# A change to a kernel

A Trainium2 kernel in Tile. Each change is traced through the code before it is run; then its result is given, and at the end why.

## The inputs

From the reference program:

~~~python
D_MODEL = 2048
BATCH = 1
SEQ = 256
DEPTH = 2
N_MIXERS = 2
N_RET_LAYERS = (DEPTH + 1) // 2
N_POOL_LAYERS = DEPTH // 2
EPS = 1e-6
N_RET_HEADS = 8
RET_QK_DIM = D_MODEL
RET_V_DIM = 2 * D_MODEL
RET_HEAD_QK = RET_QK_DIM // N_RET_HEADS
RET_HEAD_V = RET_V_DIM // N_RET_HEADS
RET_GATE_DIM = RET_V_DIM
RET_IN_COLS = 2 * RET_QK_DIM + RET_V_DIM + RET_GATE_DIM
RET_CHUNK = 128
ROPE_BASE = 10000.0
POOL_WIDTH = 2 * D_MODEL
POOL_WINDOWS = (2, 4, 8, 16)
POOL_GROUPS = len(POOL_WINDOWS)
POOL_GROUP_DIM = POOL_WIDTH // POOL_GROUPS
kernel_name = "hybrid_retention_pooling_gated"
_drawn_inputs = setup_inputs
def setup_inputs(seed: int = 0) -> dict:
    key = jax.random.key(seed)
    ks = jax.random.split(key, 13)
    f32 = jnp.float32
    nr, npl = N_RET_LAYERS, N_POOL_LAYERS
    return {
        "x": jax.random.normal(ks[0], (BATCH, SEQ, D_MODEL), f32),
        "ret_norm": 1.0 + 0.05 * jax.random.normal(ks[1], (nr, D_MODEL), f32),
        "ret_w_in": jax.random.normal(ks[2], (nr, D_MODEL, RET_IN_COLS), f32) * D_MODEL ** -0.5,
        "ret_gn": 1.0 + 0.05 * jax.random.normal(ks[3], (nr, RET_V_DIM), f32),
        "ret_w_out": jax.random.normal(ks[4], (nr, RET_V_DIM, D_MODEL), f32) * RET_V_DIM ** -0.5,
        "pool_norm": 1.0 + 0.05 * jax.random.normal(ks[5], (npl, D_MODEL), f32),
        "pool_w_in": jax.random.normal(ks[6], (npl, D_MODEL, 2 * POOL_WIDTH), f32) * D_MODEL ** -0.5,
        "pool_w_grp": jax.random.normal(ks[7], (npl, POOL_GROUPS, POOL_GROUP_DIM, POOL_GROUP_DIM), f32) * POOL_GROUP_DIM ** -0.5,
        "pool_b_grp": 0.01 * jax.random.normal(ks[8], (npl, POOL_GROUPS, POOL_GROUP_DIM), f32),
        "pool_scale": 1.0 + 0.1 * jax.random.normal(ks[9], (npl, POOL_WIDTH), f32),
        "pool_w_out": jax.random.normal(ks[10], (npl, POOL_WIDTH, D_MODEL), f32) * POOL_WIDTH ** -0.5,
        "final_norm": 1.0 + 0.05 * jax.random.normal(ks[11], (D_MODEL,), f32),
    }
def setup_inputs(seed=0):
    import zlib
    import numpy as np
    out = dict(_drawn_inputs(seed))
    spreads = {}
    factors = {'pool_b_grp': 8.0}
    for name, (base, spread) in spreads.items():
        noise = np.random.default_rng([zlib.crc32(name.encode()), seed]).standard_normal(out[name].shape)
        drawn = base * np.exp(spread * noise) if base else spread * noise
        out[name] = __import__('jax').numpy.asarray(drawn.astype(out[name].dtype))
    for name, factor in factors.items():
        out[name] = (out[name] * factor).astype(out[name].dtype)
    return out
~~~

## The kernel

This version passes the check below.

~~~python
from contextlib import ExitStack
import concourse.bass as bass
import concourse.tile as tile
from concourse import mybir
from concourse._compat import with_exitstack
F32 = mybir.dt.float32
F32R = mybir.dt.float32r
I32 = mybir.dt.int32
AF = mybir.ActivationFunctionType
ALU = mybir.AluOpType
P = 128
D = 2048
S = 256
KT = D // P
NH = 8
DV = 512
VT = 2 * D // P
WINDOWS = (2, 4, 8, 16)
NG = len(WINDOWS)
GT = VT // NG
PAD = 8
EPS = 1e-6
UNIT = 2048
HALF = UNIT // 2
ORDER = "CCCCSCSCSCSCSCSC"
NS = ORDER.count("S")
CLASSIC = ((0, 0), (0, 1), (1, 0), (2, 0), (3, 0), (1, 1), (2, 1), (4, 0), (3, 1), (4, 1))
FIRST = (16, 12)
SUMS = ("p1", "p5", "p6", "p7", "c11", "c21", "c12", "c22")
HEAD_ORDER = ("vvvvzzzz",) + ("vvvSzSzz",) * (NH - 1)
HEAD_BANKS = {"c11": 0, "c21": 1, "c12": 2, "c22": 3, "p6": 4, "p1": 5, "p5": 6, "p7": 7}
def strassen_blocks(first, j):
    k = first + 4 * (j // 2) + j % 2
    return k, k + 2
def classic_blocks(first):
    return [k4 for k4 in range(VT // 4) if not first <= 4 * k4 < first + 2 * NS]
@with_exitstack
def kernel_body(
    ctx: ExitStack,
    tc: tile.TileContext,
    xT: bass.AP,
    xN: bass.AP,
    ret_in: bass.AP,
    ret_out: bass.AP,
    pool_in: bass.AP,
    pool_grp: bass.AP,
    pool_out: bass.AP,
    vecs: bass.AP,
    g_last: bass.AP,
    rope: bass.AP,
    masks: bass.AP,
    icnt: bass.AP,
    ident: bass.AP,
    out: bass.AP,
):
    nc = tc.nc
    const = ctx.enter_context(tc.tile_pool(name="const", bufs=1))
    wpool = ctx.enter_context(tc.tile_pool(name="wpool", bufs=3))
    act = ctx.enter_context(tc.tile_pool(name="act", bufs=1))
    ev = ctx.enter_context(tc.tile_pool(name="ev", bufs=2))
    psum = ctx.enter_context(tc.tile_pool(name="psum", bufs=1, space=bass.MemoryType.PSUM))
    turns = 0
    def bank(i, name):
        return psum.tile([P, 512], F32, tag=f"b{i}", name=name)
    def next_bank(name):
        nonlocal turns
        turns += 1
        return bank((turns - 1) % 3, name)
    def split(hi, lo, src):
        nc.scalar.copy(hi, src)
        nc.vector.tensor_tensor(out=lo, in0=src, in1=hi.bitcast(F32), op=ALU.subtract)
    def split_scaled(hi, lo, src, scale):
        nc.scalar.activation(hi, src, AF.Identity, scale=scale)
        nc.vector.scalar_tensor_tensor(
            out=lo, in0=src, scalar=scale, in1=hi.bitcast(F32), op0=ALU.mult, op1=ALU.subtract
        )
    def load(src):
        raw = wpool.tile([P, UNIT], F32, tag="raw", name="raw", bufs=3)
        nc.sync.dma_start(out=raw, in_=src)
        return raw
    def pair_of(src, n):
        w = wpool.tile([P, 2, HALF], F32R, tag="w", name="w", bufs=5)
        hi, lo = w[:, 0, :n], w[:, 1, :n]
        split(hi, lo, src)
        return hi, lo
    def weights(src):
        raw = load(src)
        return [pair_of(raw[:, i * HALF : (i + 1) * HALF], HALF) for i in range(2)]
    def stationary(acc, blocks, moving):
        n = len(blocks)
        for k, (hi, lo) in enumerate(blocks):
            nc.tensor.matmul(acc, hi, moving[:, k], start=(k == 0), stop=False)
            nc.tensor.matmul(acc[:, :S], lo, moving[:, k, 0], start=False, stop=(k == n - 1))
    def blocks_of(halves, n=8):
        return [(hi[:, j * P : (j + 1) * P], lo[:, j * P : (j + 1) * P]) for hi, lo in halves for j in range(n)]
    def joined(dst, acc):
        t = ev.tile([P, S], F32, tag="hl", name="hl", bufs=2)
        nc.scalar.copy(t, acc[:, S:])
        nc.vector.tensor_tensor(out=dst, in0=acc[:, :S], in1=t, op=ALU.add)
    def column_sums(sums):
        sp = ev.tile([P, 2, S], F32R, tag="sp", name="sp", bufs=1)
        split(sp[:, 0], sp[:, 1], sums)
        tot = bank(3, "tot")
        nc.tensor.matmul(tot[:, :S], ones, sp[:, 0], start=True, stop=False)
        nc.tensor.matmul(tot[:, :S], ones, sp[:, 1], start=False, stop=True)
        return tot[:, :S]
    def rsqrt(dst, a):
        n = a.shape[-1]
        t = ev.tile([P, n], F32, tag=f"rs_t{n}", name="rs_t", bufs=1)
        nc.vector.tensor_scalar(
            out=t.bitcast(I32), in0=a.bitcast(I32), scalar1=1, scalar2=None, op0=ALU.logical_shift_right
        )
        nc.vector.tensor_scalar(
            out=dst.bitcast(I32), in0=t.bitcast(I32), scalar1=-1.0, scalar2=float(0x5F3759DF),
            op0=ALU.mult, op1=ALU.add,
        )
        newton(dst, a, 3)
    def newton(dst, a, steps):
        n = a.shape[-1]
        t = ev.tile([P, n], F32, tag=f"rs_t{n}", name="rs_t", bufs=1)
        if n == 1:
            nc.vector.tensor_scalar(out=a, in0=a, scalar1=-0.5, scalar2=None, op0=ALU.mult)
        for _ in range(steps):
            if n == 1:
                nc.vector.tensor_scalar(out=t, in0=dst, scalar1=dst, scalar2=a, op0=ALU.mult, op1=ALU.mult)
                nc.vector.tensor_scalar(out=dst, in0=t, scalar1=1.5, scalar2=dst, op0=ALU.add, op1=ALU.mult)
                continue
            nc.vector.tensor_tensor(out=t, in0=dst, in1=dst, op=ALU.mult)
            nc.vector.scalar_tensor_tensor(out=t, in0=t, scalar=-0.5, in1=a, op0=ALU.mult, op1=ALU.mult)
            nc.vector.scalar_tensor_tensor(out=dst, in0=t, scalar=1.5, in1=dst, op0=ALU.add, op1=ALU.mult)
    def rms(dst, src, scale):
        a = ev.tile([P, S], F32, tag="rs_a", name="rs_a", bufs=1)
        nc.vector.tensor_scalar(out=a, in0=src, scalar1=scale, scalar2=EPS, op0=ALU.mult, op1=ALU.add)
        rsqrt(dst, a)
    def wide(ap, n):
        return ap[:, None, :].broadcast_to([P, n, S])
    class Sum:
        def __init__(self, i, name, n):
            self.tile, self.n, self.done = bank(i, name), n, 0
        def add(self, a_hi, a_lo, w_hi, w_lo):
            for a, w in ((a_hi, w_hi), (a_hi, w_lo), (a_lo, w_hi)):
                nc.tensor.matmul(self.tile, a, w, start=(self.done == 0), stop=(self.done == self.n - 1))
                self.done += 1
    def forms_at(blocks):
        return blocks.rearrange("p k a s -> p (k a s)").rearrange("p (i f l t) -> p i f l t", f=4, l=2, t=P)
    def sides(A, first, i, a, s, forms):
        blocks = A[:, first + 4 * i : first + 4 * i + 4]
        nc.vector.tensor_tensor(out=a, in0=blocks[:, :, 0].bitcast(F32), in1=blocks[:, :, 1].bitcast(F32), op=ALU.add)
        a11, a21, a12, a22 = a[:, :2, :P], a[:, :2, P:], a[:, 2:, :P], a[:, 2:, P:]
        def put(form, src):
            split(forms[:, :, form, 0], forms[:, :, form, 1], src)
        nc.vector.tensor_tensor(out=s, in0=a21, in1=a22, op=ALU.subtract)
        put(0, s)
        nc.vector.tensor_tensor(out=a21, in0=a11, in1=a21, op=ALU.subtract)
        put(2, a21)
        nc.vector.tensor_tensor(out=s, in0=s, in1=a11, op=ALU.subtract)
        put(1, s)
        nc.vector.tensor_tensor(out=s, in0=s, in1=a12, op=ALU.add)
        put(3, s)
    def strassen_unit(raw, s, blocks, forms, sums):
        b = raw.rearrange("p (m f) -> p m f", m=4)
        nc.vector.tensor_tensor(out=s[0], in0=b[:, 1:3], in1=b[:, None, 0].broadcast_to([P, 2, 512]), op=ALU.add)
        b_hi, b_lo = pair_of(raw[:, 512:1536], 1024)
        nc.vector.tensor_tensor(out=s[1][:, 0], in0=s[0][:, 0], in1=b[:, 2], op=ALU.add)
        nc.vector.tensor_tensor(out=s[1][:, 1], in0=s[1][:, 0], in1=b[:, 3], op=ALU.add)
        b21 = pair_of(raw[:, 1536:], 512)
        t_pairs = [pair_of(x.rearrange("p m f -> p (m f)"), 1024) for x in s]
        def cut(pair, i):
            return pair[0][:, i * 512 : (i + 1) * 512], pair[1][:, i * 512 : (i + 1) * 512]
        s1, s2, s3, s4 = ((forms[:, m, 0], forms[:, m, 1]) for m in range(4))
        a11, a12, a22 = blocks
        sums["p1"].add(*a11, *cut((b_hi, b_lo), 0))
        sums["c12"].add(*s4, *cut((b_hi, b_lo), 1))
        sums["c11"].add(*a12, *b21)
        sums["p5"].add(*s1, *cut(t_pairs[0], 0))
        sums["p7"].add(*s3, *cut(t_pairs[0], 1))
        sums["p6"].add(*s2, *cut(t_pairs[1], 0))
        sums["c21"].add(*a22, *cut(t_pairs[1], 1))
    vec = const.tile([P, 128], F32, name="vec")
    nc.sync.dma_start(out=vec, in_=vecs)
    g_ret, g_pool = vec[:, 0:16], vec[:, 16:32]
    gn, b_grp, scl = vec[:, 32:64], vec[:, 64:96], vec[:, 96:128]
    ones_f = const.tile([P, P], F32, name="ones_f")
    nc.gpsimd.memset(ones_f, 1.0)
    ones = const.tile([P, P], F32R, name="ones")
    nc.scalar.copy(ones, ones_f)
    hs = act.tile([P, KT, 2, S], F32R, tag="hs", name="hs")
    with tc.tile_pool(name="rt", bufs=1) as rt:
        cold = bank(0, "cold")
        for _ in range(13):
            nc.tensor.matmul(cold[:, :P], ones_f, ones_f, start=True, stop=True)
        xin = act.tile([P, KT * S + 4 * UNIT], F32, tag="os", name="xin")
        raw4 = xin[:, KT * S :].rearrange("p (u f) -> p u f", u=4)
        xin = xin[:, : KT * S].rearrange("p (k s) -> p k s", s=S)
        qk = rt.tile([P, 4, S], F32, tag="qk", name="qk")
        accs = [bank(4 + c, "acc") for c in range(4)]
        for u in range(4):
            raw = raw4[:, u]
            queue = nc.scalar if u == 0 else nc.sync
            queue.dma_start(out=xin[:, 4 * u : 4 * u + 4], in_=xT[:, 4 * u : 4 * u + 4])
            for i in range(2 if u == 0 else 1):
                ws = slice(i * HALF, (i + 1) * HALF) if u == 0 else slice(0, UNIT)
                nc.sync.dma_start(out=raw[:, ws], in_=ret_in[u][:, ws])
            for i in range(2):
                w = wpool.tile([P, 2, HALF], F32R, tag="w", name="w", bufs=5)
                hi, lo = w[:, 0], w[:, 1]
                for j in range(2):
                    k = 4 * u + 2 * i + j
                    split_scaled(hs[:, k, 0], hs[:, k, 1], xin[:, k], g_ret[:, k : k + 1])
                    if u == 0 and i == 0:
                        ws = slice(j * 512, (j + 1) * 512)
                        split(hi[:, ws], lo[:, ws], raw[:, ws])
                if u or i:
                    split(hi, lo, raw[:, i * HALF : (i + 1) * HALF])
                for j in range(2):
                    k = 4 * u + 2 * i + j
                    for c in range(4):
                        b = slice((4 * j + c) * P, (4 * j + c + 1) * P)
                        nc.tensor.matmul(accs[c], hi[:, b], hs[:, k], start=(k == 0), stop=False)
                        nc.tensor.matmul(accs[c][:, :S], lo[:, b], hs[:, k, 0], start=False, stop=(k == KT - 1))
        late = rt.tile([P, 1], F32, name="late")
        tc.keep_in_program_order(nc.gpsimd.tensor_copy(out=late, in_=hs[:, 11, 1, :1].bitcast(F32)))
        idt = const.tile([P, P], F32, name="idt")
        tc.keep_in_program_order(nc.gpsimd.dma_start(out=idt, in_=ident))
        rp = rt.tile([P, 2, S], F32, name="rp")
        tc.keep_in_program_order(nc.gpsimd.dma_start(out=rp, in_=rope))
        for c in range(4):
            joined(qk[:, c], accs[c])
        for i in range(4):
            part = xin[:, 4 * i : 4 * i + 4]
            nc.scalar.activation(part, part, AF.Square)
        for n in (8, 4, 2):
            nc.vector.tensor_tensor(out=xin[:, :n], in0=xin[:, :n], in1=xin[:, n : 2 * n], op=ALU.add)
        ssq = ev.tile([P, S], F32, tag="ssq", name="ssq", bufs=1)
        nc.vector.tensor_tensor(out=ssq, in0=xin[:, 0], in1=xin[:, 1], op=ALU.add)
        rs = rt.tile([P, S], F32, name="rs")
        rms(rs, column_sums(ssq), 1.0 / D)
        rpr = rt.tile([P, 2, S], F32, name="rpr")
        nc.vector.tensor_tensor(out=rpr, in0=rp, in1=wide(rs, 2), op=ALU.mult)
        rst = bank(2, "rst")
        rsn = rt.tile([P, 2], F32, name="rsn")
        for t in range(2):
            nc.tensor.transpose(rst[:, t * P : (t + 1) * P], rs[:, t * P : (t + 1) * P], idt)
            nc.vector.tensor_copy(rsn[:, t : t + 1], rst[:, t * P : t * P + 1])
        os = act.tile([P, VT, 2, S], F32R, tag="os", name="os")
        unit = 4
        forms = forms_at(os[:, VT - 4 :])
        def tokens(k, t):
            ts = slice(t * P, (t + 1) * P)
            return hs[:, k, 0, ts], hs[:, k, 1, ts]
        for h in range(NH):
            if h:
                qk = rt.tile([P, 4, S], F32, tag="qk", name="qk")
            for c in range(4 if h else 0):
                blocks = blocks_of(weights(ret_in[unit]))
                unit += 1
                acc = bank(4 + c, "acc")
                stationary(acc, blocks, hs)
                joined(qk[:, c], acc)
            qs = rt.tile([P, 4, 2, S], F32R, tag="qs", name="qs")
            tcos = rt.tile([P, 2, 2, S], F32, tag="tcos", name="tcos")
            tsin = rt.tile([P, 2, 2, S], F32, tag="tsin", name="tsin")
            nc.vector.tensor_tensor(out=tcos.rearrange("p a b s -> p (a b) s"), in0=qk, in1=wide(rpr[:, 0], 4), op=ALU.mult)
            nc.vector.tensor_tensor(out=tsin.rearrange("p a b s -> p (a b) s"), in0=qk, in1=wide(rpr[:, 1], 4), op=ALU.mult)
            qr = qk.rearrange("p (a b) s -> p a b s", a=2)
            nc.vector.tensor_tensor(out=qr[:, :, 0], in0=tcos[:, :, 0], in1=tsin[:, :, 1], op=ALU.subtract)
            nc.vector.tensor_tensor(out=qr[:, :, 1], in0=tsin[:, :, 0], in1=tcos[:, :, 1], op=ALU.add)
            split(qs[:, :, 0], qs[:, :, 1], qk)
            mk = rt.tile([P, S + P], F32, tag="mk", name="mk", bufs=2)
            tc.keep_in_program_order(nc.gpsimd.dma_start(out=mk, in_=masks[h]))
            sc = bank(4, "sc").rearrange("p (m s) -> p m s", s=S)
            n = 0
            for a in range(2):
                for p, q in ((0, 0), (0, 1), (1, 0)):
                    nc.tensor.matmul(sc[:, 0], qs[:, 2 + a, p, :P], qs[:, a, q], start=(n == 0), stop=(n == 5))
                    n += 1
            n = 0
            for a in range(2):
                for p in range(2):
                    nc.tensor.matmul(sc[:, 1], qs[:, 2 + a, p, P:], qs[:, a, :, P:], start=(n == 0), stop=(n == 3))
                    n += 1
            sm = rt.tile([P, S + P], F32, tag="sm", name="sm")
            nc.scalar.copy(sm[:, S:], sc[:, 1, P:])
            nc.vector.tensor_tensor(out=sm[:, S:], in0=sc[:, 1, :P], in1=sm[:, S:], op=ALU.add)
            nc.vector.tensor_tensor(out=sm[:, :S], in0=sc[:, 0], in1=mk[:, :S], op=ALU.mult)
            nc.vector.tensor_tensor(out=sm[:, S:], in0=sm[:, S:], in1=mk[:, S:], op=ALU.mult)
            ss = rt.tile([P, 2, S + P], F32R, tag="ss", name="ss")
            split(ss[:, 0], ss[:, 1], sm)
            order = HEAD_ORDER[h]
            strassen, plain = order.count("S"), {"v": 2 * order.count("S"), "z": 2 * order.count("S")}
            sums = {}
            for name, i in HEAD_BANKS.items():
                n = 3 * strassen * (name != "c22") + 12 * order.count("v") * (name[0] == "c")
                if n:
                    sums[name] = Sum(i, name, n)
            vt = rt.tile([P, 2, DV], F32, tag="vt", name="vt")
            gz = rt.tile([P, 2, DV], F32, tag="gz", name="gz")
            done = 0
            for kind in order:
                unit += 1
                if kind == "S":
                    s = [rt.tile([P, 2, 512], F32, tag=tag, name=tag[:2]) for tag in ("tcos", "tsin")]
                    k1, k2 = strassen_blocks(0, done)
                    strassen_unit(
                        load(ret_in[unit - 1]), s, (tokens(k1, 0), tokens(k2, 0), tokens(k2, 1)), forms[:, done], sums
                    )
                    done += 1
                    if done == strassen:
                        nc.scalar.copy(vt[:, 0], sums["p1"].tile)
                        nc.vector.tensor_tensor(out=vt[:, 1], in0=sums["p6"].tile, in1=vt[:, 0], op=ALU.add)
                        nc.vector.tensor_tensor(out=gz[:, 0], in0=sums["p5"].tile, in1=vt[:, 1], op=ALU.subtract)
                        nc.vector.tensor_tensor(out=vt[:, 1], in0=sums["p7"].tile, in1=vt[:, 1], op=ALU.add)
                        nc.vector.tensor_tensor(out=gz[:, 1], in0=sums["p5"].tile, in1=vt[:, 1], op=ALU.subtract)
                    continue
                halves = weights(ret_in[unit - 1])
                for i, (hi, lo) in enumerate(halves):
                    for j in range(2):
                        for t in range(2):
                            ws = slice(j * 512, (j + 1) * 512)
                            sums[f"c{t + 1}{1 + 'vz'.index(kind)}"].add(*tokens(plain[kind], t), hi[:, ws], lo[:, ws])
                        plain[kind] += 1
            vs = rt.tile([P, 2, 2, DV], F32R, tag="vs", name="vs")
            for t in range(2):
                v, src = vt[:, t], sums[f"c{t + 1}1"].tile
                if strassen:
                    nc.vector.tensor_tensor(out=v, in0=src, in1=v, op=ALU.add)
                    src = v
                vm = rt.tile([P, 1], F32, tag="vm", name="vm", bufs=2)
                nc.scalar.activation(v, src, AF.Identity, scale=rsn[:, t : t + 1], accum_out=vm)
                nc.vector.tensor_scalar(out=vm, in0=vm, scalar1=-1.0 / DV, scalar2=None, op0=ALU.mult)
                nc.scalar.activation(vs[:, t, 0], v, AF.Identity, bias=vm)
                nc.vector.scalar_tensor_tensor(
                    out=vs[:, t, 1], in0=v, scalar=vm, in1=vs[:, t, 0].bitcast(F32), op0=ALU.add, op1=ALU.subtract
                )
            po = [bank(t, "po") for t in range(2)]
            parts = [[(0, slice(0, P))], [(0, slice(P, S)), (1, slice(S, S + P))]]
            var = rt.tile([P, 2], F32, tag="var", name="var")
            ors = rt.tile([P, 2], F32, tag="ors", name="ors")
            for t in range(2):
                n = 3 * len(parts[t])
                for keys, queries in parts[t]:
                    for p, q in ((0, 0), (0, 1), (1, 0)):
                        first, last = n == 3 * len(parts[t]), n == 1
                        nc.tensor.matmul(po[t], ss[:, p, queries], vs[:, keys, q], start=first, stop=last)
                        n -= 1
                sq = rt.tile([P, DV], F32, tag="tsin", name="osq")
                nc.scalar.activation(sq, po[t], AF.Square, accum_out=var[:, t : t + 1])
            nc.vector.tensor_scalar(out=var, in0=var, scalar1=1.0 / DV, scalar2=EPS, op0=ALU.mult, op1=ALU.add)
            rsqrt(ors, var)
            if h == 0:
                a = rt.tile([P, 4, S], F32, tag="tcos", name="a")
                x = rt.tile([P, 2, P], F32, tag="tsin", name="x")
                sides(hs, 0, 0, a, x, forms)
            og = rt.tile([P, 2, DV], F32, tag="tcos", name="og")
            for t in range(2):
                g, src = gz[:, t], sums[f"c{t + 1}2"].tile
                if strassen:
                    nc.vector.tensor_tensor(out=g, in0=src, in1=g, op=ALU.add)
                    src = g
                nc.scalar.activation(g, src, AF.Silu, scale=rsn[:, t : t + 1])
                nc.vector.scalar_tensor_tensor(
                    out=og[:, t], in0=po[t], scalar=ors[:, t : t + 1], in1=g, op0=ALU.mult, op1=ALU.mult
                )
            for i in range(2):
                turned = bank(2 + i, "turned")
                for j in range(2):
                    for t in range(2):
                        nc.tensor.transpose(
                            turned[:, j * S + t * P : j * S + (t + 1) * P], og[:, t, (2 * i + j) * P : (2 * i + j + 1) * P], idt
                        )
                for j in range(2):
                    e = 4 * h + 2 * i + j
                    split_scaled(os[:, e, 0], os[:, e, 1], turned[:, j * S : (j + 1) * S], gn[:, e : e + 1])
    def way_out(A, src, first, forms, tmp, work, y, after, ends=False):
        def blk(k, t):
            ts = slice(t * P, (t + 1) * P)
            return A[:, k, 0, ts], A[:, k, 1, ts]
        for p in range(2):
            plain = len(CLASSIC) // 2 * 12
            sums = {}
            for i, name in enumerate(SUMS):
                n = 0 if name == "c22" else 3 * NS
                sums[name] = Sum(i, name, n + (plain if name[0] == "c" else 0))
            out_of = {(t, c): sums[f"c{t + 1}{c + 1}"] for t in range(2) for c in range(2)}
            classic, strassen, held = iter(CLASSIC), 0, []
            fours = classic_blocks(first)
            def add(t, c, op, in1):
                o = y(t, 2 * p + c)
                nc.vector.tensor_tensor(out=o, in0=o, in1=in1, op=op)
            def rows(unit, t):
                (k4, c), halves = unit
                for i, (hi, lo) in enumerate(halves):
                    for j in range(2):
                        ws = slice(j * 512, (j + 1) * 512)
                        out_of[t, c].add(*blk(4 * fours[k4] + 2 * i + j, t), hi[:, ws], lo[:, ws])
            for n, kind in enumerate(ORDER):
                unit = src[p * len(ORDER) + n]
                if kind == "C":
                    u = (next(classic), weights(unit))
                    if ends and p == 1 and n >= len(ORDER) - 2:
                        held.append(u)
                    else:
                        rows(u, 0)
                        rows(u, 1)
                    if p == 0 and n in (1, 3, 5):
                        a = tmp[:, : 4 * S].rearrange("p (k s) -> p k s", s=S)
                        sides(A, first, n // 2, a, tmp[:, 4 * S : 4 * S + 2 * P].rearrange("p (k s) -> p k s", s=P), forms[n // 2])
                    if not ends and n == 5:
                        for c in (2 * p, 2 * p + 1):
                            tc.keep_in_program_order(nc.gpsimd.dma_start(out=y(None, c), in_=xN[:, :, c * 512 : (c + 1) * 512]))
                    continue
                raw = load(unit)
                s = [work.tile([P, 2, 512], F32, tag=f"s{i}", name=f"s{i}") for i in range(2)]
                k1, k2 = strassen_blocks(first, strassen)
                strassen_unit(raw, s, (blk(k1, 0), blk(k2, 0), blk(k2, 1)), forms[strassen // 2][:, strassen % 2], sums)
                strassen += 1
                if strassen == NS:
                    u = tmp[:, 4 * S + 2 * P :]
                    nc.scalar.copy(u, sums["p1"].tile)
                    add(0, 0, ALU.add, sums["c11"].tile)
                    add(0, 0, ALU.add, u)
                    after(0, 2 * p)
                    nc.vector.tensor_tensor(out=u, in0=u, in1=sums["p6"].tile, op=ALU.add)
                    add(0, 1, ALU.subtract, u)
                    add(1, 0, ALU.add, sums["c21"].tile)
                    nc.vector.tensor_tensor(out=u, in0=u, in1=sums["p7"].tile, op=ALU.add)
                    add(1, 0, ALU.add, u)
                    after(1, 2 * p)
                    add(0, 1, ALU.add, sums["p5"].tile)
                    add(1, 1, ALU.add, sums["p5"].tile)
                    add(1, 1, ALU.subtract, u)
            if held:
                with tc.manual_schedule(engines={mybir.EngineType.PE}):
                    for t in range(2):
                        for u in held:
                            rows(u, t)
            for t in range(2):
                add(t, 1, ALU.add, out_of[t, 1].tile)
                after(t, 2 * p + 1)
    with tc.tile_pool(name="pl", bufs=1) as pl:
        xn = pl.tile([P, 2, D], F32, name="xn")
        part2 = pl.tile([P, 2, 4], F32, name="part2")
        def stream(t, c):
            cs = slice(c * 512, (c + 1) * 512)
            return xn[:, :, cs] if t is None else xn[:, t, cs]
        with tc.tile_pool(name="work1", bufs=1) as work:
            tmp = pl.tile([P, 4 * S + 2 * P + 512], F32, tag="gz", name="tmp")
            forms = pl.tile([P, 4, 4, 2, P], F32R, tag="ms", name="forms")
            hs2 = act.tile([P, KT, 2, S], F32R, tag="hs", name="hs2")
            forms = [forms[:, :2], forms[:, 2:], forms_at(hs2[:, 8:12])]
            def turn(t, c):
                y = stream(t, c)
                sq = ev.tile([P, 512], F32, tag="sq", name="sqy", bufs=1)
                nc.scalar.activation(sq, y, AF.Square, accum_out=part2[:, t, c : c + 1])
                if t == 0:
                    return
                for i in range(2):
                    turned = bank(((0, 1), (2, 3))[c % 2][i], "turned")
                    for j in range(2):
                        n = 4 * c + 2 * i + j
                        for t in range(2):
                            nc.tensor.transpose(
                                turned[:, j * S + t * P : j * S + (t + 1) * P], xn[:, t, n * P : (n + 1) * P], idt
                            )
                    for j in range(2):
                        n = 4 * c + 2 * i + j
                        split_scaled(hs2[:, n, 0], hs2[:, n, 1], turned[:, j * S : (j + 1) * S], g_pool[:, n : n + 1])
            way_out(os, ret_out, FIRST[0], forms, tmp, work, stream, turn)
        second = ctx.enter_context(ExitStack())
        px = second.enter_context(tc.tile_pool(name="px", bufs=1))
        rs = pl.tile([P, S], F32, name="rs2")
        def spread_norm():
            a2 = pl.tile([P, 2], F32, name="a2")
            nc.vector.tensor_reduce(out=a2, in_=part2, op=ALU.add, axis=mybir.AxisListType.X)
            nc.vector.tensor_scalar(out=a2, in0=a2, scalar1=1.0 / D, scalar2=EPS, op0=ALU.mult, op1=ALU.add)
            r2 = pl.tile([P, 2], F32, name="r2")
            rsqrt(r2, a2)
            spread = ev.tile([P, S], F32, tag="ssq", name="spread", bufs=1)
            for t in range(2):
                nc.vector.tensor_scalar(
                    out=spread[:, t * P : (t + 1) * P], in0=idt, scalar1=r2[:, t : t + 1], scalar2=None, op0=ALU.mult
                )
            nc.scalar.copy(rs, column_sums(spread))
        gs = act.tile([P, VT, 2, S], F32R, tag="os", name="gs")
        ubuf = []
        for i in range(3):
            u = px.tile([P, PAD + S], F32, name=f"u{i}")
            nc.vector.memset(u[:, :PAD], 0.0)
            ubuf.append(u)
        wbuf = []
        for i in range(2):
            w = px.tile([P, PAD + S], F32, name=f"w{i}")
            nc.vector.memset(w[:, :PAD], 0.0)
            wbuf.append(w)
        for g, win in enumerate(WINDOWS):
            ms = pl.tile([P, GT, 2, S], F32R, tag="ms", name="ms")
            ic = px.tile([P, S], F32, tag="ic", name="ic")
            tc.keep_in_program_order(nc.gpsimd.dma_start(out=ic, in_=icnt[:, g]))
            for c in range(GT):
                blocks = blocks_of(weights(pool_in[2 * GT * g + c]))
                acc = next_bank("acc")
                stationary(acc, blocks, hs2)
                if g == c == 0:
                    spread_norm()
                u = ubuf[c % 3]
                joined(u[:, PAD:], acc)
                nc.vector.tensor_tensor(out=u[:, PAD:], in0=u[:, PAD:], in1=rs, op=ALU.mult)
                src, step, b = u, 1, 0
                while step < win:
                    dst = wbuf[b]
                    nc.vector.tensor_tensor(
                        out=dst[:, PAD:], in0=src[:, PAD:], in1=src[:, PAD - step : PAD - step + S], op=ALU.add
                    )
                    src, step, b = dst, 2 * step, 1 - b
                mx = px.tile([P, S], F32, tag="mx", name="mx")
                nc.vector.tensor_tensor(out=mx, in0=src[:, PAD:], in1=ic, op=ALU.mult)
                nc.vector.tensor_tensor(out=mx, in0=mx, in1=u[:, PAD:], op=ALU.subtract)
                split(ms[:, c, 0], ms[:, c, 1], mx)
            gz = pl.tile([P, GT, S], F32, tag="gz", name="gz2")
            for c in range(GT):
                blocks = blocks_of(weights(pool_in[2 * GT * g + GT + c]))
                acc = next_bank("acc")
                stationary(acc, blocks, hs2)
                joined(gz[:, c], acc)
                nc.vector.tensor_tensor(out=gz[:, c], in0=gz[:, c], in1=rs, op=ALU.mult)
                nc.scalar.activation(gz[:, c], gz[:, c], AF.Silu)
            for c in range(GT // 2):
                halves = weights(pool_grp[GT // 2 * g + c])
                for i in range(2):
                    e = GT * g + 2 * c + i
                    acc = next_bank("acc")
                    stationary(acc, blocks_of(halves[i : i + 1]), ms)
                    t = ev.tile([P, S], F32, tag="hl", name="hl", bufs=2)
                    nc.scalar.copy(t, acc[:, S:])
                    m = px.tile([P, S], F32, tag="mx", name="m")
                    nc.vector.scalar_tensor_tensor(
                        out=m, in0=acc[:, :S], scalar=b_grp[:, e : e + 1], in1=t, op0=ALU.add, op1=ALU.add
                    )
                    nc.vector.scalar_tensor_tensor(
                        out=m, in0=m, scalar=scl[:, e : e + 1], in1=gz[:, 2 * c + i], op0=ALU.mult, op1=ALU.mult
                    )
                    split(gs[:, e, 0], gs[:, e, 1], m)
        second.close()
        gb = pl.tile([P, D], F32, tag="gz", name="gb")
        tc.keep_in_program_order(nc.gpsimd.dma_start(out=gb, in_=g_last))
        part = pl.tile([P, 2, 4], F32, name="part")
        nc.scalar.activation(part[:, 0, :1], gs[:, VT - 1, 0, :1].bitcast(F32), AF.Square)
        nc.scalar.activation(part[:, 0, :1], part[:, 0, :1], AF.Sqrt)
        base = pl.tile([P, 2], F32, name="base")
        def norm(t, c):
            y, cs = stream(t, c), slice(c * 512, (c + 1) * 512)
            sq = ev.tile([P, 512], F32, tag="sq", name="sqn", bufs=1)
            nc.scalar.activation(sq, y, AF.Square, accum_out=part[:, t, c : c + 1])
            if c == 2:
                nc.vector.tensor_reduce(out=base[:, t : t + 1], in_=part[:, t, :3], op=ALU.add, axis=mybir.AxisListType.X)
                nc.vector.tensor_scalar(
                    out=base[:, t : t + 1], in0=base[:, t : t + 1], scalar1=1.0 / D, scalar2=EPS,
                    op0=ALU.mult, op1=ALU.add,
                )
            nc.gpsimd.tensor_tensor(out=y, in0=y, in1=gb[:, cs], op=ALU.mult)
            if c < 3:
                return
            a = ev.tile([P, 1], F32, tag="rs_a1", name="rs_a", bufs=2)
            r = ev.tile([P, 1], F32, tag="rs_r1", name="rs_r", bufs=2)
            root = ev.tile([P, 1], F32, tag="rs_q1", name="root", bufs=2)
            nc.scalar.activation(root, part[:, t, c : c + 1], AF.Sqrt, scale=1.0 / D, bias=base[:, t : t + 1])
            nc.vector.tensor_scalar(
                out=a, in0=part[:, t, c : c + 1], scalar1=1.0 / D, scalar2=base[:, t : t + 1],
                op0=ALU.mult, op1=ALU.add,
            )
            nc.vector.reciprocal(out=r, in_=root)
            newton(r, a, 1)
            for q in range(4):
                ps = slice(q * 512, (q + 1) * 512)
                piece = xn[:, t, ps]
                if q == 1 or (q > 1 and t == 0):
                    nc.scalar.activation(piece, piece, AF.Identity, scale=r)
                else:
                    eng = nc.gpsimd if t == 0 else nc.vector
                    eng.tensor_scalar(out=piece, in0=piece, scalar1=r, scalar2=None, op0=ALU.mult)
                nc.sync.dma_start(out=out[t][:, ps], in_=piece)
        with tc.tile_pool(name="work2", bufs=1) as work:
            tmp = pl.tile([P, 4 * S + 2 * P + 512], F32, tag="ms", name="tmp")
            forms = act.tile([P, 6, 4, 2, P], F32R, tag="hs", name="forms")
            forms = [forms[:, 2 * i : 2 * i + 2] for i in range(3)]
            way_out(gs, pool_out, FIRST[1], forms, tmp, work, stream, norm, True)
def _layout(inputs):
    import numpy as np
    f = np.float32
    def units(w):
        k, n = w.shape
        w = w.reshape(k // P, P, n // P, P).transpose(2, 1, 0, 3).reshape(n // P, P, k)
        if k == 2 * UNIT:
            w = w.reshape(n // P, P, 2, UNIT).transpose(0, 2, 1, 3)
        elif 2 * k == UNIT:
            w = w.reshape(n // P // 2, 2, P, k).transpose(0, 2, 1, 3)
        return np.ascontiguousarray(w).reshape(-1, P, UNIT)
    def head_units(v, z, order):
        units, j = [], 0
        plain = {"v": 2 * order.count("S"), "z": 2 * order.count("S")}
        for kind in order:
            if kind == "S":
                k1, k2 = strassen_blocks(0, j)
                units.append(np.stack([z[k1], v[k1], z[k2], v[k2]]))
                j += 1
            else:
                units.append((v if kind == "v" else z)[plain[kind] : plain[kind] + 4])
                plain[kind] += 4
        return np.stack(units).transpose(0, 2, 1, 3).reshape(-1, P, UNIT)
    def mixed_units(w, first):
        w = w.reshape(VT, P, 4, 512)
        units = []
        for c in (0, 2):
            classic, j = iter(CLASSIC), 0
            for kind in ORDER:
                if kind == "C":
                    k, i = next(classic)
                    k4 = 4 * classic_blocks(first)[k]
                    units.append(w[k4 : k4 + 4, :, c + i])
                else:
                    k1, k2 = strassen_blocks(first, j)
                    units.append(np.stack([w[k1, :, c + 1], w[k1, :, c], w[k2, :, c + 1], w[k2, :, c]]))
                    j += 1
        return np.stack(units).transpose(0, 2, 1, 3).reshape(-1, P, UNIT)
    def by_partition(v):
        return v.reshape(-1, P).T
    w = inputs["ret_w_in"][0]
    q = units(w[:, :D]).reshape(NH, 2, P, UNIT)
    k = units(w[:, D : 2 * D]).reshape(NH, 2, P, UNIT)
    v = w[:, 2 * D : 4 * D].reshape(KT, P, NH, DV)
    z = w[:, 4 * D :].reshape(KT, P, NH, DV)
    vz = np.stack([head_units(v[:, :, h], z[:, :, h], HEAD_ORDER[h]) for h in range(NH)])
    ret_in = np.concatenate([q, k, vz], axis=1).reshape(-1, P, UNIT)
    first = ret_in[:4].reshape(4, P, 4, 4, P).transpose(2, 1, 3, 0, 4).reshape(4, P, UNIT)
    ret_in = np.concatenate([first, ret_in[4:]])
    w = inputs["pool_w_in"][0]
    u = units(w[:, : 2 * D]).reshape(NG, GT, P, UNIT)
    z = units(w[:, 2 * D :]).reshape(NG, GT, P, UNIT)
    pool_in = np.concatenate([u, z], axis=1).reshape(-1, P, UNIT)
    pool_grp = np.concatenate([units(m) for m in inputs["pool_w_grp"][0]])
    vecs = np.concatenate(
        [
            by_partition(inputs["ret_norm"][0]),
            by_partition(inputs["pool_norm"][0]),
            by_partition(inputs["ret_gn"][0]),
            by_partition(inputs["pool_b_grp"][0]),
            by_partition(inputs["pool_scale"][0]),
        ],
        axis=1,
    )
    half = np.arange(P, dtype=f)
    inv = f(10000.0) ** (-half / f(P))
    ang = np.arange(S, dtype=f)[None, :] * inv[:, None]
    rope = np.stack([np.cos(ang), np.sin(ang)], axis=1)
    lg = np.log1p(-np.exp2(f(-5.0) - np.arange(NH, dtype=f)))
    diff = (np.arange(S)[None, None, :] - np.arange(S).reshape(2, P, 1)).astype(f)
    m = np.where(diff[None] >= 0, np.exp(np.maximum(diff, f(0.0))[None] * lg[:, None, None, None]), f(0.0))
    masks = (m * f(1.0 / 16.0)).transpose(0, 2, 1, 3).reshape(NH, P, 2 * S)
    masks = np.concatenate([masks[:, :, :S], masks[:, :, S + P :]], axis=2)
    t = np.arange(S)
    icnt = np.stack([f(1.0) / np.minimum(t + 1, w).astype(f) for w in WINDOWS])
    icnt = np.broadcast_to(icnt[None], (P, NG, S))
    return {
        "xT": inputs["x"][0].T.reshape(KT, P, S).transpose(1, 0, 2),
        "xN": inputs["x"][0].reshape(2, P, D).transpose(1, 0, 2),
        "ret_in": ret_in,
        "ret_out": mixed_units(inputs["ret_w_out"][0], FIRST[0]),
        "pool_in": pool_in,
        "pool_grp": pool_grp,
        "pool_out": mixed_units(inputs["pool_w_out"][0], FIRST[1]),
        "vecs": vecs,
        "g_last": np.broadcast_to(inputs["final_norm"], (P, D)),
        "rope": rope,
        "masks": masks,
        "icnt": icnt,
        "ident": np.eye(P, dtype=f),
    }
def kernel(**inputs):
    import numpy as np
    import concourse.bacc as bacc
    from concourse.bass_utils import run_bass_kernel_spmd
    nc = bacc.Bacc("TRN2", target_bir_lowering=False, num_devices=1, dynamic_dma_scratch_size=2048)
    arrays, args = {}, []
    for name, a in _layout({n: np.asarray(a) for n, a in inputs.items()}).items():
        a = np.ascontiguousarray(a)
        arrays[f"in_{name}"] = a
        args.append(nc.dram_tensor(f"in_{name}", a.shape, mybir.dt.from_np(a.dtype), kind="ExternalInput").ap())
    args.append(nc.dram_tensor("out", (2, P, D), F32, kind="ExternalOutput").ap())
    with tile.TileContext(nc, schedule_with_timeline_sim=True) as tc:
        kernel_body(tc, *args)
    r = run_bass_kernel_spmd(nc, [arrays], core_ids=[0])
    return r.results[0]["out"].reshape(1, S, D)
~~~

## The check

Each version is built for the chip and then run in the instruction-level simulator with its race detector on. The run must end, and the outputs must be finite and agree with the reference within bounds. A version can fail by a data race, a semaphore race, a deadlock, NaN or inf, wrong values, a read of memory that it has not written, or a refusal by the build. The simulator fills memory that was never written with NaN and refuses most reads of bytes that still belong to an earlier tile. Tile gives a tile its slot at its first write; tiles of one tag take their slots in the order in which the code first writes them, while other ready work may be reordered; a deadlock over slots is found when the kernel is built.

## Change 1, to the kernel above

~~~diff
--- before.py
+++ after.py
@@ -22,7 +22,7 @@
 EPS = 1e-6
 UNIT = 2048
 HALF = UNIT // 2
-ORDER = "CCCCSCSCSCSCSCSC"
+ORDER = "CCCSCSCSCSCSCSCC"
 NS = ORDER.count("S")
 CLASSIC = ((0, 0), (0, 1), (1, 0), (2, 0), (3, 0), (1, 1), (2, 1), (4, 0), (3, 1), (4, 1))
 FIRST = (16, 12)
@@ -402,10 +402,10 @@
                     else:
                         rows(u, 0)
                         rows(u, 1)
-                    if p == 0 and n in (1, 3, 5):
+                    if p == 0 and n in (0, 2, 4):
                         a = tmp[:, : 4 * S].rearrange("p (k s) -> p k s", s=S)
                         sides(A, first, n // 2, a, tmp[:, 4 * S : 4 * S + 2 * P].rearrange("p (k s) -> p k s", s=P), forms[n // 2])
-                    if not ends and n == 5:
+                    if not ends and n == 4:
                         for c in (2 * p, 2 * p + 1):
                             tc.keep_in_program_order(nc.gpsimd.dma_start(out=y(None, c), in_=xN[:, :, c * 512 : (c + 1) * 512]))
                     continue
~~~

### Trace

1. Hunk by hunk.
   - Hunk 1 changes `ORDER` to "CCCSCSCSCSCSCSCC". It is read by `NS`, by the `way_out` loop and by `mixed_units` on the host.
   - Hunk 2 moves the `sides` calls from trips 1, 3, 5 to 0, 2, 4 (tiles `tmp`, `forms`).
   - Hunk 2 also moves the `xN` load from trip 5 to trip 4 (tile `xn`, Pool DMA queue).

2. Counts. The new string has S at 3, 5, 7, 9, 11, 13 and C at 0, 1, 2, 4, 6, 8, 10, 12, 14, 15. That is six S and ten C, so `NS` stays 6, `CLASSIC` supplies exactly ten pairs, and `classic_blocks` still excludes twelve blocks. For `first`=16 the fours are 0, 1, 2, 3, 7; for 12 they are 0, 1, 2, 6, 7.

3. Does the host data follow? `mixed_units` walks the same `ORDER` with its own `iter(CLASSIC)`, and the kernel reads `src[p * len(ORDER) + n]`. Trip 3 of each pass is a Strassen unit on both sides, and trip 14 is classic pair (3, 1) on both.

4. Are the forms written before they are read? The `sides` call sits inside `if kind == "C"`; trips 0, 2 and 4 are all C. `n // 2` gives 0, 1, 2, so all three forms are made. Readers take `forms[strassen // 2]`: trips 3 and 5 read forms 0, trips 7 and 9 forms 1, trips 11 and 13 forms 2. The writers at 0, 2, 4 precede each of them. Pass p=1 rereads the same tiles.

5. Does something overwrite forms 2 early in the first `way_out`? It is `forms_at(hs2[:, 8:12])`. In p=0, `turn` writes `hs2` indices 0 to 7. In p=1, `after(1, 2)` writes 8 to 11, but only under `if strassen == NS`, after the trip-13 matmuls in program order, and Tile tracks that write after read.

6. Residual load. Trip 4 is C, so `if not ends and n == 4` fires in both passes, for columns 2p and 2p+1. The first `add` on `xn` comes at trip 13, so every `in0=o` has been loaded. Only its place moves, still after the first S, as before.

7. The combination at trip 13 reads `c11` and `c21`; are they finished? Column-0 classic pairs are list positions 0, 2, 3, 4, 7, at trips 0, 2, 4, 6, 12. Five units of 12 products give 60, and six S give 18 each, 78 in all. The last column-0 unit, (4, 0), lands at trip 12, before 13, so `stop` has been issued and the sums are whole. `p1`, `p5`, `p6`, `p7` have 18 each by trip 13.

8. `c12` and `c22` take column-1 pairs at trips 1, 8, 10, 14, 15. `c12` totals 18+60=78 and `c22` totals 60, matching `n`. They are read only in the last loop, `add(t, 1, ALU.add, out_of[t, 1].tile)`, after trips 14 and 15 or after the held block.

9. Held units. The condition `n >= len(ORDER) - 2` formerly caught only trip 15; now it catches 14 and 15 in the last pass. Each holds two `w` tiles, so four of `bufs=5` stay live until the held rows. Could slots run out? Trip 13 takes four `w` tiles (`b_hi`, `b21`, two of `t_pairs`), but their matmuls precede the held block and free them. Afterwards 2+2=4 fit, and no later `w` tile is asked for. Raw tiles are freed by their splits: two of three.

10. Held order runs t=0 over both units, 24 products into `c12`, then t=1 into `c22`. Both are column 1, so nothing of column 0 is deferred past trip 13. `done` counts in emission order, so `stop` falls on the last product of each. `norm` uses no PE work that could lie behind the manual region. The inner rules of `manual_schedule` are not printed.

11. PSUM banks. In p=0, `turned` for column 0 takes banks 0 and 1 after `p1`, while `p5` in bank 1 is still read by two later `add` lines. Those reads depend on no transpose, so they can go ahead and release the bank. The extra classic unit at trip 14 writes banks 6 and 7 only. The next p=1 write of bank 2 comes at trip 3, after the column-1 `turned` tiles in program order. The Trainium skill says same-bank engine accesses must be ordered; Tile's dependencies order these.

12. Sizes, `tmp` slices and tags are unaltered, so no space question arises. Values are the same products in a different summation order.

13. Weighing. Every index, count and layout moves together by one trip. The riskiest new item is two units held at once; four live `w` tiles against `bufs=5` in `pair_of` closes it. The forecast is a pass.

Verdict before the run: it passes the check (chance of passing: 94 in 100).

### Result

The version passed the check. It also gave the right result on a Trainium2 chip.

## Why change 1 passed

A near version read memory that it had not written, or went out of bounds:

~~~text
RuntimeError: Attempt to read data for sbuf tensor xn_4670 (id: 549) accessed memory that's potentially conflicting with
  - qk_4103 (line 253, id: 482)
~~~

From that version to this one:

~~~diff
--- before.py
+++ after.py
@@ -406,5 +406,5 @@
                         a = tmp[:, : 4 * S].rearrange("p (k s) -> p k s", s=S)
                         sides(A, first, n // 2, a, tmp[:, 4 * S : 4 * S + 2 * P].rearrange("p (k s) -> p k s", s=P), forms[n // 2])
-                    if not ends and n == 5:
+                    if not ends and n == 4:
                         for c in (2 * p, 2 * p + 1):
                             tc.keep_in_program_order(nc.gpsimd.dma_start(out=y(None, c), in_=xN[:, :, c * 512 : (c + 1) * 512]))
~~~

The new `ORDER` turns trip 5 from C into S and trip 4 from S into C. The residual load into `xn` sits inside `if kind == "C":`, ahead of its `continue`, so an S trip never reaches it. With `if not ends and n == 5:` the test would be false on every C trip of the first `way_out`, and `xn` would get no load in either pass.

`if not ends and n == 4:` keeps it right. Trip 4 is C in both passes; pass p loads columns 2p and 2p+1 through `y(None, c)`, so all four are in. The first use, `add(0, 0, ALU.add, sums["c11"].tile)`, comes at trip 13, and `add` reads its target through `in0=o`.

The near version differs only in that test, with `n == 5`. Its message refuses a read of `xn` whose bytes conflict with `qk`, a tile of the closed `rt` pool. The refused read is likely that first `add`; the message names the tiles, not the instruction. The deciding fact is the branch in the code; the refusal of an earlier tile's bytes is the stated check.

The `sides` trips 0, 2 and 4 are all C too, so the three forms are made before trips 3, 7 and 11 first read them. This version also gave the right result on the chip; the near one on a chip is not run.

The trace in hindsight. The forecast was right. Step 6 decided it: trip 4 is C, the load fires in both passes, and the first read of `xn` is at trip 13. It did not spell out that a test left at 5 would never fire.

Step 13 is false in "Every index, count and layout moves together by one trip". `NS` stays six, trips 0, 1, 2 and 15 stay C, and the six S trips, the `sides` trips and the load move one earlier. Step 13 also ranked the held `w` tiles as riskiest; the near run failed at `xn`.

Step 10 left the inner rules of `manual_schedule` open as not printed; the result settles that two held units build and run here.

To carry over. When a schedule string is reordered, check every test on the trip number that sits inside a branch on the trip's kind: the named trip must still be of that kind, or the load it guards never runs.
